# A change to a kernel

A Trainium2 kernel in Tile for eight cores. Each change is traced through the code before it is run; then its result is given, and at the end why.

## The inputs

From the reference program:

~~~python
D_MODEL = 1024
BATCH = 1
SEQ = 1024
DEPTH = 1
CHUNK = 64
Q_BLOCK = 128
SB_WIDTH = D_MODEL // 2
SB_HEAD_DIM = 64
SB_HEADS = SB_WIDTH // SB_HEAD_DIM
ML_WIDTH = D_MODEL - SB_WIDTH
ML_HEADS = 4
ML_HEAD_DIM = ML_WIDTH // ML_HEADS
MIX_WIDTH = SB_WIDTH + ML_WIDTH
CONV_WIDTH = 4
IN_SIZES = (SB_WIDTH, SB_WIDTH, SB_WIDTH, 2 * ML_WIDTH, ML_WIDTH, ML_WIDTH, ML_HEADS, ML_HEADS)
IN_WIDTH = 3 * SB_WIDTH + 4 * ML_WIDTH + 2 * ML_HEADS
PEER_HEADS = 8
PEER_NKEYS = 128
PEER_EXPERTS = PEER_NKEYS * PEER_NKEYS
PEER_TOPK = 16
PEER_QDIM = 256
PEER_HALF = PEER_QDIM // 2
PEER_TOKEN_BLOCK = 128
N_MOD = 6
EPS = 1e-6
kernel_name = "hybrid_stickbreak_mlstm_peer_adaln"
_drawn_inputs = setup_float32
def setup_float32(seed: int = 0) -> dict:
    key = jax.random.key(0)
    ks = jax.random.split(key, 20)
    nrm = jax.random.normal
    D = D_MODEL
    return {
        "x": nrm(ks[0], (BATCH, SEQ, D), jnp.float32),
        "c": nrm(ks[1], (BATCH, D), jnp.float32),
        "w_ada": nrm(ks[2], (DEPTH, D, N_MOD * D), jnp.float32) * (0.5 * D ** -0.5),
        "b_ada": nrm(ks[3], (DEPTH, N_MOD * D), jnp.float32) * 0.02,
        "g_norm1": 1.0 + 0.02 * nrm(ks[4], (DEPTH, D), jnp.float32),
        "w_in": nrm(ks[5], (DEPTH, D, IN_WIDTH), jnp.float32) * D ** -0.5,
        "b_igate": 0.1 * nrm(ks[6], (DEPTH, ML_HEADS), jnp.float32),
        "b_fgate": 3.0 + 3.0 * jax.random.uniform(ks[7], (DEPTH, ML_HEADS), jnp.float32),
        "conv_w": nrm(ks[8], (DEPTH, CONV_WIDTH, 2 * ML_WIDTH), jnp.float32) * CONV_WIDTH ** -0.5,
        "g_q_sb": 1.0 + 0.02 * nrm(ks[9], (DEPTH, SB_HEAD_DIM), jnp.float32),
        "g_k_sb": 1.0 + 0.02 * nrm(ks[10], (DEPTH, SB_HEAD_DIM), jnp.float32),
        "g_out_sb": 1.0 + 0.02 * nrm(ks[11], (DEPTH, SB_HEADS, SB_HEAD_DIM), jnp.float32),
        "g_out_ml": 1.0 + 0.02 * nrm(ks[12], (DEPTH, ML_HEADS, ML_HEAD_DIM), jnp.float32),
        "w_out": nrm(ks[13], (DEPTH, MIX_WIDTH, D), jnp.float32) * MIX_WIDTH ** -0.5,
        "g_norm2": 1.0 + 0.02 * nrm(ks[14], (DEPTH, D), jnp.float32),
        "w_q_peer": nrm(ks[15], (DEPTH, D, PEER_HEADS * PEER_QDIM), jnp.float32) * D ** -0.5,
        "sub_keys": nrm(ks[16], (DEPTH, PEER_HEADS, 2, PEER_NKEYS, PEER_HALF), jnp.float32) * PEER_HALF ** -0.5,
        "expert_u": nrm(ks[17], (DEPTH, PEER_EXPERTS, D), jnp.float32) * D ** -0.5,
        "expert_v": nrm(ks[18], (DEPTH, PEER_EXPERTS, D), jnp.float32),
    }
def setup_float32(seed=0):
    import zlib
    import numpy as np
    out = dict(_drawn_inputs(seed))
    spreads = {}
    factors = {'g_norm1': 4.454,
     'b_igate': 200.0,
     'g_q_sb': 7.626,
     'g_k_sb': 7.393,
     'g_out_sb': 50.415,
     'g_out_ml': 81.545,
     'g_norm2': 15.128}
    for name, (base, spread) in spreads.items():
        noise = np.random.default_rng([zlib.crc32(name.encode()), seed]).standard_normal(out[name].shape)
        drawn = base * np.exp(spread * noise) if base else spread * noise
        out[name] = __import__('jax').numpy.asarray(drawn.astype(out[name].dtype))
    for name, factor in factors.items():
        out[name] = (out[name] * factor).astype(out[name].dtype)
    return out
def setup_inputs():
    return {k: jnp.asarray(v).astype(jnp.bfloat16) for k, v in setup_float32(0).items()}
~~~

## The kernel

This version passes the check below. Parts that the changes do not touch are left out, as marked.

~~~python
from concourse import mybir
import concourse.bass as bass
from concourse.kernels.custom_comms.mesh import (
    tile_mesh_allgather_device,
    tile_mesh_alltoall_device,
)
RG = [list(range(8))]
BF = mybir.dt.bfloat16
F32 = mybir.dt.float32
I32 = mybir.dt.int32
AF = mybir.ActivationFunctionType
ALU = mybir.AluOpType
AX = mybir.AxisListType
EPS = 1e-6
P = 128
def input_shard_spec():
    A = ("core_a", "core_b", "hbm")
    return {
        "b_igate": (None, ("core_a", "core_b")),
        "b_fgate": (None, ("core_a", "core_b")),
        "g_out_sb": (None, A, None),
        "g_out_ml": (None, ("core_a", "core_b"), "hbm"),
        "expert_u": (None, A, None),
        "expert_v": (None, A, None),
    }
def kernel(tc, ins, outs):
    nc = tc.nc
    V, S, G, T = nc.vector, nc.scalar, nc.gpsimd, nc.tensor
# ... lines 29 to 31 left out
    def dbg(name, ap):
        if dbg_list is None or name not in dbg_list:
            return
        d = nc.dram_tensor(name, list(ap.shape), ap.dtype)
        nc.sync.dma_start(out=d[tuple(slice(None) for _ in ap.shape)], in_=ap)
    pidv = nc.vector.partition_id()
    ET = mybir.EngineType
    es = ExitStack()
    with es:
        ps = es.enter_context(tc.psum_pool(name="ps", bufs=1))
        def mm_tile(shape, dt=F32, tag="mm", bufs=3):
            return ps.tile(shape, dt, name=tag, tag=tag, bufs=bufs)
        p0 = es.enter_context(tc.sbuf_pool(name="p0", bufs=1, side="left"))
        identF = p0.tile([P, P], F32, name="identF")
        G.memset(identF[:], 1.0)
        G.affine_select(identF[:], identF[:], pattern=[[-1, P]], compare_op=ALU.is_equal, fill=0.0, base=0, channel_multiplier=1)
        ident = p0.tile([P, P], BF, name="ident")
        G.tensor_copy(ident[:], identF[:])
        onesB = p0.tile([P, P], BF, name="onesB")
        G.memset(onesB[:], 1.0)
        UT = p0.tile([P, 8, 2048], BF, name="UT")
        skT = p0.tile([P, 16, P], BF, name="skT")
        modc1 = p0.tile([P, 8, 2], F32, name="modc1")
        modc2 = p0.tile([P, 8, 4], F32, name="modc2")
        x1T = p0.tile([P, 8, P], F32, name="x1T")
        cols = p0.tile([P, 40], F32, name="cols")
        er = es.enter_context(ExitStack())
        ea = es.enter_context(ExitStack())
        pe_ = ea.enter_context(tc.sbuf_pool(name="pea", bufs=1, side="right"))
        xT = pe_.tile([P, 8, 1024], BF, name="xT")
        WA = pe_.tile([P, 8, 386], BF, name="WA")
        WB = pe_.tile([P, 8, 256], BF, name="WB")
        WAh = pe_.tile([P, 8, 386], BF, name="WAh")
        WAl = pe_.tile([P, 8, 128], BF, name="WAl")
        WBh = pe_.tile([P, 8, 256], BF, name="WBh")
        e1 = ea.enter_context(ExitStack())
        p1 = e1.enter_context(tc.sbuf_pool(name="pea1", bufs=1, side="right"))
        stA = p1.tile([16, P], BF, name="stA")
        stD = p1.tile([7, P], BF, name="stD")
        stB = p1.tile([15, P], BF, name="stB")
        stC = p1.tile([1, P], BF, name="stC")
        wada1 = p1.tile([P, 8, 256], BF, name="wada1")
        wada2 = p1.tile([P, 8, 512], BF, name="wada2")
        xn = p1.tile([P, 8, 1024], BF, name="xn")
        dma = nc.sync.dma_start
        r8 = lambda a: a.rearrange("o (k p) -> (o k) p", p=P)
        dma(out=stA[0:8, :], in_=r8(ins["c"]))
        dma(out=stA[8:16, :], in_=r8(ins["g_norm1"]))
# ... lines 80 to 82 left out
        dma(out=wada1[:], in_=wav[:, :, ds(pid * 256, 256)])
        dma(out=stD[0:2, :], in_=r8(ins["b_ada"][:, ds(pid * 256, 256)]))
        dma(out=stD[2:6, :], in_=r8(ins["b_ada"][:, ds(pid * 512 + 2048, 512)]))
        dma(out=stD[6:7, 0:64], in_=ins["g_out_sb"][0])
        dma(out=stD[6:7, 64:128], in_=ins["g_out_ml"][0])
# ... lines 88 to 90 left out
        dma(out=xn[:, 0:2], in_=xv[:, 0:2])
        dma(out=WA[:, :, 0:64], in_=wv_[:, :, ds(pid * 64, 64)])
        ms1 = es.enter_context(ExitStack())
        ms1.enter_context(tc.manual_schedule(engines={ET.PE, ET.DVE, ET.Activation}))
# ... lines 95 to 97 left out
        sc_e = p1.tile([P, 8], F32, name="sc_e")
# ... lines 99 to 101 left out
        cs = p1.tile([P, 8, 2], BF, name="cs")
        V.tensor_copy(cs[:, :, 0], sc_e[:])
        V.tensor_tensor(cs[:, :, 1], sc_e[:], cs[:, :, 0], op=ALU.subtract)
        pm = mm_tile([P, 2, 2], tag="ml", bufs=2)
# ... lines 106 to 108 left out
        tpd = mm_tile([P, 7], BF, tag="ut", bufs=1)
        T.transpose(tpd[:], stD[:], ident[0:7, 0:7])
        V.tensor_copy(cols[:, 16:23], tpd[:])
        ml1 = p1.tile([P, 2], F32, name="ml1")
# ... lines 113 to 115 left out
        mod1 = modc1[:].rearrange("p r f -> p (r f)")
        mod2 = modc2[:].rearrange("p r f -> p (r f)")
        g1_ = ml1[0:1, 0:1]
        bif = p0.tile([P, 2], BF, name="bif")
        gqk = p0.tile([P, 2, 64], BF, name="gqk")
        V.tensor_copy(WA[0:1, 0, 64:384:64], g1_.to_broadcast([1, 5]))
        V.tensor_copy(WA[0:1, 0, 384:386], g1_.to_broadcast([1, 2]))
        V.tensor_copy(xn[0:1, 2::2, 0:1], g1_.unsqueeze(1).to_broadcast([1, 3, 1]))
        V.tensor_copy(WB[0:1, 0, 0:129:128], g1_.to_broadcast([1, 2]))
        V.tensor_copy(wada2[0:1, 0, 0:1], g1_)
        V.tensor_copy(bif[0:1, 0:2], g1_.to_broadcast([1, 2]))
        V.tensor_copy(gqk[0:1, :, 0:1], g1_.unsqueeze(1).to_broadcast([1, 2, 1]))
        V.tensor_copy(stB[0:1, 0:1], g1_)
        V.tensor_copy(stC[0:1, 0:1], g1_)
        srcs = [
            (64, 64, pid * 64 + 512),
            (128, 64, pid * 64 + 1024),
            (192, 64, pid * 64 + 3072),
# ... lines 134 to 138 left out
        for o, n, s_ in srcs:
            dma(out=WA[:, :, o : o + n], in_=wv_[:, :, ds(s_, n)])
        for a in range(1, 4):
            dma(out=xn[:, 2 * a : 2 * a + 2], in_=xv[:, 2 * a : 2 * a + 2])
            if a == 1:
                dma(out=bif[:, 0:1], in_=ins["b_igate"][0].partition_broadcast(P))
                dma(out=bif[:, 1:2], in_=ins["b_fgate"][0].partition_broadcast(P))
                dma(out=gqk[:, 0], in_=ins["g_q_sb"][0].partition_broadcast(P))
                dma(out=gqk[:, 1], in_=ins["g_k_sb"][0].partition_broadcast(P))
                dma(out=stB[0:4, :], in_=ins["conv_w"][0][:, ds(hd * P, P)])
                dma(out=stB[4:8, :], in_=ins["conv_w"][0][:, ds(hd * P + 512, P)])
                dma(out=stB[8:15, :], in_=ins["g_norm2"][:, 0:896].rearrange("o (k p) -> (o k) p", p=P))
                dma(out=stC[:], in_=ins["g_norm2"][:, 896:1024])
        dma(out=WB[:, :, 0:128], in_=wv_[:, :, ds(hd * P + 1536, P)])
        dma(out=WB[:, :, 128:256], in_=wv_[:, :, ds(hd * P + 2048, P)])
        dma(out=wada2[:], in_=wav[:, :, ds(pid * 512 + 2048, 512)])
        negh = p0.tile([P, 16], F32, name="negh")
        G.memset(negh[:], -0.5)
        rstd = p0.tile([P, 8], F32, name="rstd")
        ss = p1.tile([P, 8], F32, name="ss")
        junk = p1.tile([P, 1024], BF, name="junk")
        def x_square(t):
            S.activation(junk[:], xn[:, t], AF.Square, accum_out=ss[:, t : t + 1])
        def x_rstd(t):
            s2 = slice(t - 1, t + 1)
            G.tensor_scalar(ss[:, s2], ss[:, s2], 1.0 / 1024, EPS, op0=ALU.mult, op1=ALU.add)
            G.tensor_tensor(rstd[:, s2], ss[:, s2], negh[:, s2], op=ALU.pow)
        def x_transpose(t):
            tx = mm_tile([P, 8, P], BF, tag=("tp", "ut")[t % 2], bufs=1)
            for k in range(8):
                T.transpose(tx[:, k], xn[:, t, k * P : (k + 1) * P], ident[:])
            V.tensor_copy(xT[:, :, t * P : (t + 1) * P], tx[:])
# ... lines 171 to 174 left out
        A1 = p1.tile([P, 8], F32, name="A1")
# ... lines 176 to 178 left out
        sh1 = p1.tile([P, 8], BF, name="sh1")
# ... lines 180 to 182 left out
        bA = pe_.tile([P, 386], F32, name="bA")
        def shift_row():
            pb = mm_tile([P, 386], tag="ml", bufs=2)
            for k in range(8):
                T.matmul(pb[:], lhsT=sh1[:, k : k + 1].to_broadcast([P, P]), rhs=WA[:, k], start=(k == 0), stop=(k == 7))
            S.copy(bA[:], pb[:])
        def shift_gates():
            V.tensor_tensor(bA[:, 384:386], bA[:, 384:386], bif[:], op=ALU.add)
        eb = es.enter_context(ExitStack())
        pPr = eb.enter_context(tc.sbuf_pool(name="ppr", bufs=1, side="left"))
        qkA = pPr.tile([P, 8, 2, 64], F32, name="qkA")
        vv = pPr.tile([P, 8, 257], BF, name="vv")
        G.memset(vv[:, :, 256:257], 1.0)
        vifA = pPr.tile([P, 8, 2], F32, name="vifA")
        u = pPr.tile([P, 2, 1027], BF, name="u")
        G.memset(u[:, :, 0:3], 0.0)
        mS = pPr.tile([P, P], BF, name="mS")
        G.affine_select(mS[:], onesB[:], pattern=[[1, P]], compare_op=ALU.is_gt, fill=0.0, base=0, channel_multiplier=-1)
        ntri = pPr.tile([P, P], BF, name="ntri")
        nones = pPr.tile([P, P], BF, name="nones")
        G.memset(nones[:], -1.0)
        G.affine_select(ntri[:], nones[:], pattern=[[-1, P]], compare_op=ALU.is_gt, fill=0.0, base=0, channel_multiplier=1)
        nid = pPr.tile([P, P], BF, name="nid")
        G.affine_select(nid[:], nones[:], pattern=[[-1, P]], compare_op=ALU.is_equal, fill=0.0, base=0, channel_multiplier=1)
        mneg = pPr.tile([P, P], F32, name="mneg")
        G.memset(mneg[:], 0.0)
        G.affine_select(mneg[:], mneg[:], pattern=[[1, P]], compare_op=ALU.is_ge, fill=-1e30, base=0, channel_multiplier=-1)
        utri = pPr.tile([P, P], BF, name="utri")
        G.affine_select(utri[:], onesB[:], pattern=[[1, P]], compare_op=ALU.is_ge, fill=0.0, base=0, channel_multiplier=-1)
        M4 = pPr.tile([P, 2, 2, P], BF, name="M4")
# ... lines 213 to 217 left out
        sp = pPr.tile([P, base[4]], BF, name="sp")
        spn = pPr.tile([P, base[4]], BF, name="spn")
        wT = spn
        def pair(tile, q, m):
            return tile[:, base[q] + 512 * m : base[q] + 512 * (m + 1)]
        Q1 = pPr.tile([P, 8, 2, 64], BF, name="Q1", tag="b2", bufs=3)
        Q2 = pPr.tile([P, 8, 2, 64], BF, name="Q2", tag="b2", bufs=3)
        K1 = pPr.tile([P, 8, 2, 64], BF, name="K1", tag="b2", bufs=3)
        QKT = pPr.tile([P, 3, 1024], BF, name="QKT")
        rqk = pPr.tile([P, 8, 2], F32, name="rqk")
        gg = p0.tile([P, 64], F32, name="gg")
        def proj_a(t):
            pp = mm_tile([P, 386])
            for k in range(8):
                T.matmul(pp[:], lhsT=xT[:, k, t * P : (t + 1) * P], rhs=WAh[:, k], start=(k == 0), stop=False, skip_group_check=True)
            for k in range(8):
                T.matmul(pp[:, 0:128], lhsT=xT[:, k, t * P : (t + 1) * P], rhs=WAl[:, k], start=False, stop=(k == 7), skip_group_check=True)
            return pp
        def extract_a(t, pp):
            r = rstd[:, t : t + 1]
            V.scalar_tensor_tensor(qkA[:, t].rearrange("p a d -> p (a d)"), pp[:, 0:128], r, bA[:, 0:128], op0=ALU.mult, op1=ALU.add)
            V.scalar_tensor_tensor(vv[:, t, 0:256], pp[:, 128:384], r, bA[:, 128:384], op0=ALU.mult, op1=ALU.add)
            V.scalar_tensor_tensor(vifA[:, t], pp[:, 384:386], r, bA[:, 384:386], op0=ALU.mult, op1=ALU.add)
        def sb_stat(t):
            for a in range(2):
                jq = pPr.tile([P, 64], F32, name="jq", tag="jq", bufs=2)
                S.activation(jq[:], qkA[:, t, a], AF.Square, accum_out=rqk[:, t, a : a + 1])
            G.tensor_scalar(rqk[:, t], rqk[:, t], 1.0 / 64, EPS, op0=ALU.mult, op1=ALU.add)
            G.tensor_tensor(rqk[:, t], rqk[:, t], negh[:, 0:2], op=ALU.pow)
        def sb_norm(t):
            qn = pPr.tile([P, 64], F32, name="qn", tag="qn", bufs=2)
            V.scalar_tensor_tensor(qn[:], qkA[:, t, 0], rqk[:, t, 0:1], gg[:], op0=ALU.mult, op1=ALU.mult)
            S.activation(K1[:, t, 0], qkA[:, t, 1], AF.Copy, scale=rqk[:, t, 1:2])
            S.copy(Q1[:, t], qn[:].unsqueeze(1).to_broadcast([P, 2, 64]))
            V.scalar_tensor_tensor(K1[:, t, 1], qkA[:, t, 1], rqk[:, t, 1:2], K1[:, t, 0], op0=ALU.mult, op1=ALU.subtract)
            V.tensor_tensor(Q2[:, t], qn[:].unsqueeze(1).to_broadcast([P, 2, 64]), Q1[:, t], op=ALU.subtract)
        def sb_transpose(q):
            tq = mm_tile([P, 3, 2, P], BF, tag="tp", bufs=1)
            for a in range(2):
                for i, src in enumerate((Q1, Q2, K1)):
                    T.transpose(tq[:, i, a], src[:, 2 * q + a].rearrange("p a d -> p (a d)"), ident[:])
            V.tensor_copy(QKT[:, :, 256 * q : 256 * (q + 1)], tq[:].rearrange("p i a t -> p i (a t)"))
        def sb_z(q):
            sl = slice(256 * q, 256 * (q + 1))
            for m in range(q, -1, -1):
                pz = mm_tile([P, 2, 256], tag="ml", bufs=2)
                for a in range(2):
                    i = 2 * m + a
                    T.matmul(pz[:, a], lhsT=QKT[:, 2, i * P : (i + 1) * P], rhs=QKT[:, 0, sl], start=True, stop=False)
                    T.matmul(pz[:, a], lhsT=QKT[:, 2, i * P : (i + 1) * P], rhs=QKT[:, 1, sl], start=False, stop=True)
                pzf = pz[:].rearrange("p a t -> p (a t)")
                S.activation(pair(sp, q, m), pzf, AF.Softplus)
                spl = S.activation(pair(spn, q, m), pzf, AF.Softplus, scale=-1.0)
                if m == q:
                    V.tensor_tensor(pair(sp, q, m), pair(sp, q, m), M4[:].rearrange("p a b t -> p (a b t)"), op=ALU.mult)
            return spl
        def split(col8, name):
            hl = pPr.tile([P, 2, 8], BF, name=name)
            V.tensor_copy(hl[:, 0], col8)
            V.tensor_tensor(hl[:, 1], col8, hl[:, 0], op=ALU.subtract)
            return hl
        def rows(hl, evac):
            for h in range(2):
                pr = mm_tile([P, 4, P], tag="py", bufs=1)
                for t in range(4):
                    for a in range(2):
                        T.matmul(pr[:, t], lhsT=hl[:, a, h * 4 + t : h * 4 + t + 1].to_broadcast([P, P]), rhs=ident[:], start=(a == 0), stop=(a == 1))
                evac(h, pr[:].rearrange("p a b -> p (a b)"))
        pps = {0: proj_a(0)}
        shift_row()
        x_transpose(2)
# ... lines 289 to 321 left out
        ms1.close()
        tpb2 = mm_tile([P, 18], BF, tag="py", bufs=1)
        T.transpose(tpb2[:, 0:15], stB[:], ident[0:15, 0:15])
        T.transpose(tpb2[:, 16:17], stC[:], ident[0:1, 0:1])
        V.tensor_copy(cols[:, 24:39], tpb2[:, 0:15])
        V.tensor_copy(cols[:, 39:40], tpb2[:, 16:17])
        sb_norm(3)
        sb_stat(4)
        sb_transpose(1)
        sb_z(0)
        sb_norm(4)
        extract_a(5, proj_a(5))
        sb_stat(5)
        sb_norm(5)
        sb_z(1)
        sb_transpose(2)
# ... lines 338 to 343 left out
        lfn = pPr.tile([P, 8], F32, name="lfn")
        S.activation(lfn[:], vifA[:, :, 1], AF.Softplus, scale=-1.0)
        sb_transpose(3)
        sb_z(2)
        dgc = pPr.tile([P, 8, P], BF, name="dgc")
        for j in range(8):
            G.tensor_scalar(dgc[:, j], ident[:], cols[:, 24 + j : 25 + j], None, op0=ALU.mult)
        Lr = pPr.tile([P, 1024], F32, name="Lr", tag="Lr")
        Cn = pPr.tile([P, 1024], F32, name="Cn")
        Mr = pPr.tile([P, 1024], F32, name="Mr")
        lfh = split(lfn[:], "lfh")
        igh = split(vifA[:, :, 0], "igh")
        rows(lfh, lambda h, pr: S.copy(Lr[:, h * 512 : (h + 1) * 512], pr))
        pfx = pPr.tile([P, 8], F32, name="pfx")
        V.tensor_tensor_scan(pfx[:], lfn[:], lfn[:], 0.0, op0=ALU.add, op1=ALU.max)
        V.tensor_tensor(pfx[:], pfx[:], lfn[:], op=ALU.subtract)
        pfh = split(pfx[:], "pfh")
        pcn = mm_tile([P, 8], tag="py", bufs=1)
        for a in range(2):
            T.matmul(pcn[:], lhsT=utri[:], rhs=lfh[:, a], start=(a == 0), stop=False)
        for a in range(2):
            T.matmul(pcn[:], lhsT=onesB[:], rhs=pfh[:, a], start=False, stop=(a == 1))
        cnc = pPr.tile([P, 8], F32, name="cnc")
        V.tensor_copy(cnc[:], pcn[:])
        gc = pPr.tile([P, 8], F32, name="gc")
        V.tensor_tensor(gc[:], cnc[:], vifA[:, :, 0], op=ALU.add)
        V.tensor_tensor_scan(Cn[:], Lr[:], Lr[:], 0.0, op0=ALU.add, op1=ALU.max)
        gr = pPr.tile([P, 1024], F32, name="gr", tag="Lr")
        rows(igh, lambda h, pr: V.tensor_tensor(gr[:, h * 512 : (h + 1) * 512], pr, Cn[:, h * 512 : (h + 1) * 512], op=ALU.add))
        V.tensor_tensor_scan(Mr[:], gr[:], gr[:], 0.0, op0=ALU.max, op1=ALU.max)
        Mv = Mr[:].rearrange("p (t n) -> p t n", n=P)
        Mend = Mv[:, :, P - 1]
        one1 = pPr.tile([1, 1], F32, name="one1")
        G.memset(one1[:], 1.0)
        pM = mm_tile([P, 8], tag="py", bufs=1)
        for t in range(8):
            T.matmul(pM[:, t : t + 1], lhsT=Mr[0:1, t * P : (t + 1) * P], rhs=one1[:], start=True, stop=True)
        em = pPr.tile([P, 8], F32, name="em")
        V.tensor_tensor(em[:], cnc[:], pM[:], op=ALU.subtract)
        D = pPr.tile([P, 8, P], F32, name="D", tag="s1k", bufs=2)
        V.tensor_tensor(D[:], mneg[:].unsqueeze(1).to_broadcast([P, 8, P]), Mv, op=ALU.subtract)
        wi = pPr.tile([P, 7, P], F32, name="wi", tag="s1k", bufs=2)
        V.tensor_tensor(wi[:], Mend[:, 0:7].unsqueeze(2).to_broadcast([P, 7, P]), Mv[:, 1:8], op=ALU.subtract)
        kw = pPr.tile([P, 8], F32, name="kw")
        V.tensor_tensor(kw[:], gc[:], Mend, op=ALU.subtract)
        dc = pPr.tile([P, 7], F32, name="dc")
        V.tensor_tensor(dc[:], Mend[:, 0:7], Mend[:, 1:8], op=ALU.subtract)
        spl = sb_z(3)
        rrow = pe_.tile([P, 1024], F32, name="rrow")
        rsh = split(rstd[:], "rsh")
        rows(rsh, lambda h, pr: S.copy(rrow[:, h * 512 : (h + 1) * 512], pr))
        for k in range(8):
            S.activation(WBh[:, k], WB[:, k], AF.Copy, scale=A1[:, k : k + 1])
        pb2 = mm_tile([P, 2])
        for f in range(2):
            for k in range(8):
                T.matmul(pb2[:, f : f + 1], lhsT=WB[:, k, f * P : (f + 1) * P], rhs=sh1[:, k : k + 1], start=(k == 0), stop=(k == 7))
        bB = pe_.tile([P, 2], F32, name="bB")
        V.tensor_copy(bB[:], pb2[:])
        for f in (1, 0):
            for h in range(2):
                pp = mm_tile([P, 512])
                for k in range(8):
                    T.matmul(pp[:], lhsT=WBh[:, k, f * P : (f + 1) * P], rhs=xT[:, k, h * 512 : (h + 1) * 512], start=(k == 0), stop=(k == 7))
                tmp = pPr.tile([P, 512], F32, name="ctmp", tag="ctmp", bufs=2)
                V.tensor_tensor(tmp[:], pp[:], rrow[:, h * 512 : (h + 1) * 512], op=ALU.mult)
                V.tensor_scalar(u[:, f, 3 + h * 512 : 3 + (h + 1) * 512], tmp[:], bB[:, f : f + 1], None, op0=ALU.add)
        xTo = p0.tile([P, 8, P], BF, name="xTo")
        V.tensor_copy(xTo[:], xT[:, :, ds(pidv * P, P)])
        pm2 = mm_tile([P, 4, 2])
        for q in range(4):
            for k in range(8):
                T.matmul(pm2[:, q, :], lhsT=wada2[:, k, q * P : (q + 1) * P], rhs=cs[:, k, :], start=(k == 0), stop=(k == 7))
        ml2 = p0.tile([P, 4], F32, name="ml2")
        V.tensor_reduce(ml2[:], pm2[:], axis=AX.X, op=ALU.add)
        V.tensor_tensor(ml2[:], ml2[:], cols[:, 18:22], op=ALU.add)
        tile_mesh_allgather_device(tc, modc2[:], ml2[:], "R p f -> S p R f", replica_groups=RG)
        A2 = p0.tile([P, 8], F32, name="A2")
        V.scalar_tensor_tensor(A2[:], mod2[:, 16:24], 1.0, cols[:, 32:40], op0=ALU.add, op1=ALU.mult)
        ea.close()
        pR2 = er.enter_context(tc.sbuf_pool(name="pr2", bufs=1, side="right", reuse_waits="tile"))
        wo = pR2.tile([P, 8, 1024], BF, name="wo")
        wq = pR2.tile([P, 8, 2048], BF, name="wq")
        skn = pR2.tile([P, 16, P], BF, name="skn")
        pB = eb.enter_context(tc.sbuf_pool(name="pb", bufs=1, side="left", reuse_waits="tile"))
        wov = ins["w_out"][0]
        wqv = ins["w_q_peer"][0].rearrange("(k p) n -> p k n", p=P)
        uv = ins["expert_u"][0].rearrange("(i p) d -> p i d", p=P)
        uns = {}
        def u_load(i):
            uns[i] = pR2.tile([P, 1024], BF, name="un", tag="un", bufs=4)
            dma(out=uns[i][:], in_=uv[:, i])
        def u_rest(a, b, tags=("ut",)):
            for i in range(a, b):
                if i < 16:
                    if i not in uns:
                        u_load(i)
                    src, dst = uns[i][:], UT[:, :, i * P : (i + 1) * P]
                else:
                    src, dst = skn[:].rearrange("p a b -> p (a b)")[:, (i - 16) * 1024 : (i - 15) * 1024], skT[:, (i - 16) * 8 : (i - 15) * 8]
                tu = mm_tile([P, 8, P], BF, tag=tags[i % len(tags)], bufs=1)
                for k in range(8):
                    T.transpose(tu[:, k], src[:, k * P : (k + 1) * P], ident[:])
                (V.tensor_copy if i % 2 == 0 else S.copy)(dst, tu[:])
        for i in range(4):
            u_load(i)
        dma(out=wo[0:64], in_=wov[0:512].rearrange("(r p) n -> p r n", p=64))
        dma(out=wo[64:128], in_=wov[512:1024].rearrange("(r p) n -> p r n", p=64))
        with tc.issue_after(spl.ins):
            S.activation(em[:], em[:], AF.Exp)
# ... lines 454 to 458 left out
            wva = pB.tile([P, 8, 129], BF, name="wva")
            V.tensor_tensor(wva[:], vv[:, :, 128:257], kw[:].unsqueeze(2).to_broadcast([P, 8, 129]), op=ALU.mult)
            th1 = pB.tile([P, 8, 64], F32, name="th1")
            S.activation(th1[:], vv[:, :, 64:128], AF.Tanh, scale=0.5)
        qk = pB.tile([P, 2, 1024], BF, name="qk")
        for f in (1, 0):
            for h in range(2):
# ... lines 466 to 468 left out
                th = pPr.tile([P, 512], F32, name="th", tag="ctmp", bufs=2)
# ... lines 470 to 472 left out
        kn = pPr.tile([P, 8, P], BF, name="kn", tag="b2", bufs=3)
# ... lines 474 to 477 left out
        SCL = 0.25 * 128 ** -0.5
        qi = pB.tile([P, 7, P], BF, name="qi")
        V.scalar_tensor_tensor(qi[:], qk[:, 0, 128:1024].rearrange("p (t n) -> p t n", n=P), SCL, wi[:], op0=ALU.mult, op1=ALU.mult)
        Pm = pPr.tile([P, 8, P], BF, name="Pm", tag="b2", bufs=3)
        for h in range(2):
            pS = mm_tile([P, 4, P], tag="ml", bufs=2)
# ... lines 484 to 487 left out
        Cs = pB.tile([P, 7, 129], F32, name="Cs")
        Cb = pB.tile([P, 7, 129], BF, name="Cb")
        for g in (0, 3, 6):
            n = min(3, 7 - g)
            pU = mm_tile([P, n, 129], tag="ml", bufs=2)
# ... lines 493 to 500 left out
        nO = pB.tile([P, 8, 64], F32, name="nO")
        den = pB.tile([P, 8], F32, name="den")
        sn = pB.tile([P, 8], F32, name="sn")
        for g in (0, 3, 6):
            n = min(3, 8 - g)
            pn = mm_tile([P, n, 129], tag="ml", bufs=2)
# ... lines 507 to 513 left out
            hh = pB.tile([P, 3, P], F32, name="hh", tag="hh", bufs=3)
            V.tensor_tensor(hh[:, 0:n], pn[:, :, 0:128], den[:, g : g + n].unsqueeze(2).to_broadcast([P, n, P]), op=ALU.mult)
            G.tensor_copy(nO[:, g : g + n], hh[:, 0:n, 0:64])
            hj = pB.tile([P, 3, P], F32, name="hj", tag="hh", bufs=3)
# ... lines 518 to 521 left out
        mixN = pPr.tile([P, 8, P], BF, name="mixN", tag="b2", bufs=3)
        V.scalar_tensor_tensor(th1[:], th1[:], 1.0, nO[:], op0=ALU.add, op1=ALU.mult)
        V.tensor_tensor(mixN[:, :, 64:128], th1[:], sn[:].unsqueeze(2).to_broadcast([P, 8, 64]), op=ALU.mult)
        py = mm_tile([P, 8, 64], tag="py", bufs=1)
        ysq = pB.tile([P, 64], F32, name="ysq")
        ry = pB.tile([P, 8], F32, name="ry")
        tm = mm_tile([P, 8, P], BF, tag="tp", bufs=1)
        mixT = pPr.tile([P, 8, P], BF, name="mixT", tag="b2", bufs=3)
        for q in range(4):
            R = None
            for m in range(q, -1, -1):
# ... lines 533 to 544 left out
                if m:
                    Rn = pB.tile([P, 256], BF, name="Rn", tag="Rn", bufs=4)
# ... lines 547 to 549 left out
                    R = Rn
# ... lines 551 to 562 left out
        mixR = pPr.tile([P, 8, P], BF, name="mixR", tag="b2", bufs=3)
        tile_mesh_alltoall_device(tc, mixR[:], mixT[:], replica_groups=RG)
        u_rest(0, 10)
        dma(out=skn[:], in_=ins["sub_keys"][0].rearrange("h p n c -> n (h p) c"))
# ... lines 567 to 570 left out
        epsc = p0.tile([P, 1], F32, name="epsc")
        G.memset(epsc[:], EPS)
        tc.keep_in_program_order(S.preload_act_table_set("natural_log_exp_and_others"))
        xsq = pPr.tile([P, 8, P], BF, name="xsq", tag="b2", bufs=3)
        x1A = pPr.tile([P, 8, P], F32, name="x1A", tag="s1k", bufs=2)
        pq = mm_tile([P, P], tag="ml", bufs=2)
# ... lines 577 to 587 left out
        r2 = pB.tile([P, P], F32, name="r2")
        S.activation(r2[:], pq[:], AF.Ln, scale=1.0 / 1024, bias=epsc[:])
        S.activation(r2[:], r2[:], AF.Exp, scale=-0.5)
        h2T = p0.tile([P, 8, P], BF, name="h2T")
# ... lines 592 to 602 left out
        eb.close()
        pC = es.enter_context(tc.sbuf_pool(name="pc", bufs=1, side="left", reuse_waits="tile"))
        hall = pC.tile([P, 8, 8, P], BF, name="hall")
        tile_mesh_allgather_device(
            tc, hall[:].rearrange("p r k t -> p r (k t)"), h2T[:].rearrange("p k t -> p (k t)"), "R p f -> S p R f", replica_groups=RG
        )
        act = pC.tile([P, 16, 1024], BF, name="act")
        TB = 16
        iob = pC.tile([P, P, TB], BF, name="iob")
        G.iota(iob[:], pattern=[[1, P], [0, TB]], base=0, channel_multiplier=0, allow_small_or_imprecise_dtypes=True)
        g2bc = pC.tile([P, 1024], F32, name="g2bc")
        x1r = pC.tile([P, 8, P], BF, name="x1r")
        tr = pC.tile([P, 3, P], BF, name="tr")
        g2h = pC.tile([P, 2, 8], BF, name="g2h")
        V.tensor_copy(g2h[:, 0], mod2[:, 24:32])
        V.tensor_tensor(g2h[:, 1], mod2[:, 24:32], g2h[:, 0], op=ALU.subtract)
        qT = pC.tile([P, 16, P], BF, name="qT")
# ... lines 620 to 626 left out
        er.close()
        pG = es.enter_context(tc.sbuf_pool(name="pg", bufs=1, side="right", reuse_waits="tile"))
        Vw = pG.tile([P, 16, 1024], BF, name="Vw")
        vv = ins["expert_v"][0].rearrange("(i p) d -> p i d", p=P)
        for i in range(16):
            dma(out=Vw[:, i], in_=vv[:, i])
        Gr = pG.tile([P, 8, 8, 16, 16], BF, name="Gr")
        et = es.enter_context(ExitStack())
        pT = et.enter_context(tc.sbuf_pool(name="pt", bufs=1, side="left", reuse_waits="tile"))
        io7 = pT.tile([P, 4, P], I32, name="io7")
        G.iota(io7[:], pattern=[[0, 4], [1, P]], base=0, channel_multiplier=0)
        sc = pT.tile([P, 16, P], F32, name="sc")
        for h in range(4):
            pq4 = mm_tile([P, 4, P], tag="ml", bufs=2)
# ... lines 641 to 648 left out
        ts = pT.tile([P, 16, 16], F32, name="ts")
# ... lines 650 to 653 left out
        tid = pT.tile([P, 16, 16], I32, name="tid")
        V.tensor_scalar(tid[:], ts[:].bitcast(I32), 127, None, op0=ALU.bitwise_and)
        tidv = tid[:].rearrange("p (h a) k -> p h a k", a=2)
        tih = pT.tile([P, 8, 16], I32, name="tih")
        V.tensor_scalar(tih[:], tidv[:, :, 0], 7, None, op0=ALU.logical_shift_left)
        tdf = pT.tile([P, 16, 16], F32, name="tdf")
        V.tensor_tensor(tdf[:], ts[:], ts[:, :, 0:1].to_broadcast([P, 16, 16]), op=ALU.subtract)
        tdv = tdf[:].rearrange("p (h a) k -> p h a k", a=2)
        t0 = pT.tile([P, 8, 16], F32, name="t0")
        V.tensor_scalar(t0[:], tdv[:, :, 0], -0.25, None, op0=ALU.add)
        NC = 54
        cd = pT.tile([P, 8, NC], F32, name="cd")
        pl = pT.tile([P, 8, NC], I32, name="pl")
# ... lines 667 to 682 left out
        bs = pT.tile([P, 8, 16], F32, name="bs")
# ... lines 684 to 687 left out
        sel = pT.tile([P, 2, 128], I32, name="sel")
        bsi = bs[:].rearrange("p a b -> p (a b)").bitcast(I32)
        V.tensor_scalar(sel[:, 1], bsi, 127, None, op0=ALU.bitwise_and)
        V.tensor_scalar(sel[:, 0], bsi, 16383, 7, op0=ALU.bitwise_and, op1=ALU.logical_shift_right)
        trip = pT.tile([P, 3, 128], BF, name="trip")
        V.tensor_copy(trip[:, 0:2], sel[:])
        ex = pT.tile([P, 8, 16], F32, name="ex")
        V.tensor_tensor(ex[:], bs[:], bs[:, :, 0:1].to_broadcast([P, 8, 16]), op=ALU.subtract)
        exs = pT.tile([P, 8], F32, name="exs")
        def topk_end():
            S.activation(ex[:], ex[:], AF.Exp)
            V.tensor_reduce(exs[:], ex[:], axis=AX.X, op=ALU.add)
            V.reciprocal(exs[:], exs[:])
            V.tensor_tensor(trip[:, 2].rearrange("p (h k) -> p h k", h=8), ex[:], exs[:].unsqueeze(2).to_broadcast([P, 8, 16]), op=ALU.mult)
        def dense_u(i):
            for h in range(2):
                pu = mm_tile([P, 512])
                for k in range(8):
                    T.matmul(pu[:], lhsT=UT[:, k, i * P : (i + 1) * P], rhs=hall[:, h * 4 : (h + 1) * 4, k], start=(k == 0), stop=(k == 7))
                S.activation(act[:, i, h * 512 : (h + 1) * 512], pu[:], AF.Gelu)
        with tc.manual_schedule(engines={ET.PE, ET.Activation}):
            dense_u(0)
            x1s = pT.tile([P, 8, P], BF, name="x1s")
            for h in range(2):
                pr = mm_tile([P, 4, P], tag="ml", bufs=2)
                for q in range(4):
                    for a in range(2):
                        T.matmul(pr[:, q], lhsT=g2h[:, a, h * 4 + q : h * 4 + q + 1].to_broadcast([P, P]), rhs=ident[:], start=(a == 0), stop=(a == 1))
                S.copy(g2bc[:, h * 512 : (h + 1) * 512], pr[:].rearrange("p a b -> p (a b)"))
                pr = mm_tile([P, 4, P], tag="py", bufs=1)
                for q in range(4):
                    T.transpose(pr[:, q], x1T[:, h * 4 + q], identF[:])
                S.copy(x1s[:, h * 4 : h * 4 + 4], pr[:])
                dense_u(1 + h)
            tile_mesh_alltoall_device(tc, x1r[:], x1s[:], replica_groups=RG)
            for i in range(3, 6):
                dense_u(i)
            topk_end()
            et.close()
            e3 = es.enter_context(ExitStack())
            p3 = e3.enter_context(tc.sbuf_pool(name="p3", bufs=1, side="left", reuse_waits="tile"))
            tpt = mm_tile([P, 3, P], BF, tag="tp", bufs=1)
            for i in range(3):
                T.transpose(tpt[:, i], trip[:, i], ident[:])
            V.tensor_copy(tr[:], tpt[:])
            nu = 6
            for c in range(8):
                tsl = slice(c * TB, (c + 1) * TB)
                shp = [P, P, TB]
                Ih = p3.tile([P, P, TB], BF, name="Ih", tag="Ih", bufs=2)
                V.tensor_tensor(Ih[:], iob[:], tr[:, 0, tsl].unsqueeze(1).to_broadcast(shp), op=ALU.is_equal)
                Jh = p3.tile([P, P, TB], BF, name="Jh", tag="Jh", bufs=2)
                V.tensor_tensor(Jh[:], iob[:], tr[:, 1, tsl].unsqueeze(1).to_broadcast(shp), op=ALU.is_equal)
                V.tensor_tensor(Jh[:], Jh[:], tr[:, 2, tsl].unsqueeze(1).to_broadcast(shp), op=ALU.mult)
                if c != 1:
                    dense_u(nu)
                    nu += 1
                Gs = p3.tile([P, P, TB], BF, name="Gs", tag="Gs", bufs=2)
                for b in range(TB // 4):
                    pg = mm_tile([P, 4, P], tag="ml", bufs=2)
                    for q in range(4):
                        t = b * 4 + q
                        T.matmul(pg[:, q], lhsT=Jh[:, :, t], rhs=Ih[:, :, t], start=True, stop=True)
                    S.copy(Gs[:, :, b * 4 : b * 4 + 4].rearrange("p i t -> p t i"), pg[:])
                tile_mesh_alltoall_device(
                    tc, Gr[:, c].rearrange("p r i t -> p r (i t)"), Gs[:].rearrange("p (s i) t -> p s (i t)", s=8), replica_groups=RG
                )
            while nu < 16:
                dense_u(nu)
                nu += 1
        e3.close()
        pD = es.enter_context(tc.sbuf_pool(name="pd", bufs=1, side="left", reuse_waits="tile"))
        ov = outs[0][0].rearrange("(t p) d -> p t d", p=P)
        def finish(t, rcv):
            sm = pD.tile([P, P], F32, name="sm", tag="smo", bufs=2)
            V.tensor_reduce(sm[:], rcv[:].rearrange("p r d -> p d r"), axis=AX.X, op=ALU.add)
            fin = pD.tile([P, P], BF, name="fin", tag="fin", bufs=2)
            V.tensor_tensor(fin[:], sm[:], x1r[:, t], op=ALU.add)
            og = pD.tile([P, 8, P], BF, name="og", tag="og", bufs=2)
            tile_mesh_allgather_device(tc, og[:], fin[:], "R p f -> S p R f", replica_groups=RG)
            dma(out=ov[:, t], in_=og[:].rearrange("p r d -> p (r d)"))
        def gate(t):
            for c in range(8):
                asl = act[:, :, t * P + c * TB : t * P + (c + 1) * TB]
                V.tensor_tensor(asl, asl, Gr[:, c, t], op=ALU.mult)
        with tc.manual_schedule(engines={ET.PE, ET.DVE}):
# ... lines 774 to 776 left out
            for t in range(8):
                snd = pD.tile([P, 8, P], BF, name="snd", tag="snd", bufs=2)
# ... lines 779 to 788 left out
                rcv = pD.tile([P, 8, P], BF, name="rcv", tag="rcv", bufs=2)
# ... lines 790 to 793 left out
~~~

## The check

Each version is built for the chip and then run in the instruction-level simulator with its race detector on. The run must end, and the outputs must be finite and agree with the reference within bounds. A version can fail by a data race, a semaphore race, a deadlock, NaN or inf, wrong values, a read of memory that it has not written, or a refusal by the build. The simulator fills memory that was never written with NaN and refuses most reads of bytes that still belong to an earlier tile. Tile gives a tile its slot at its first write; tiles of one tag take their slots in the order in which the code first writes them, while other ready work may be reordered; a deadlock over slots is found when the kernel is built.

## Change 1, to the kernel above

~~~diff
--- before.py
+++ after.py
@@ -56,6 +56,12 @@
         x1T = p0.tile([P, 8, P], F32, name="x1T")
         cols = p0.tile([P, 40], F32, name="cols")
         er = es.enter_context(ExitStack())
+        pU = er.enter_context(tc.sbuf_pool(name="pu", bufs=1, side="right", reuse_waits="tile"))
+        uns = {}
+        def u_tile(i):
+            uns[i] = pU.tile([P, 1024], BF, name="un", tag="un", bufs=4)
+        for i in range(4):
+            u_tile(i)
         ea = es.enter_context(ExitStack())
         pe_ = ea.enter_context(tc.sbuf_pool(name="pea", bufs=1, side="right"))
         xT = pe_.tile([P, 8, 1024], BF, name="xT")
@@ -127,6 +133,8 @@
         V.tensor_copy(gqk[0:1, :, 0:1], g1_.unsqueeze(1).to_broadcast([1, 2, 1]))
         V.tensor_copy(stB[0:1, 0:1], g1_)
         V.tensor_copy(stC[0:1, 0:1], g1_)
+        for i in range(4):
+            V.tensor_copy(uns[i][0:1, 0:1], g1_)
         srcs = [
             (64, 64, pid * 64 + 512),
             (128, 64, pid * 64 + 1024),
@@ -152,6 +160,9 @@
         dma(out=WB[:, :, 0:128], in_=wv_[:, :, ds(hd * P + 1536, P)])
         dma(out=WB[:, :, 128:256], in_=wv_[:, :, ds(hd * P + 2048, P)])
         dma(out=wada2[:], in_=wav[:, :, ds(pid * 512 + 2048, 512)])
+        uv = ins["expert_u"][0].rearrange("(i p) d -> p i d", p=P)
+        for i in range(4):
+            dma(out=uns[i][:], in_=uv[:, i])
         negh = p0.tile([P, 16], F32, name="negh")
         G.memset(negh[:], -0.5)
         rstd = p0.tile([P, 8], F32, name="rstd")
@@ -278,11 +289,11 @@
             return hl
         def rows(hl, evac):
             for h in range(2):
-                pr = mm_tile([P, 4, P], tag="py", bufs=1)
+                pr = mm_tile([P, 4, P], tag=("py", "ut")[h], bufs=1)
                 for t in range(4):
                     for a in range(2):
                         T.matmul(pr[:, t], lhsT=hl[:, a, h * 4 + t : h * 4 + t + 1].to_broadcast([P, P]), rhs=ident[:], start=(a == 0), stop=(a == 1))
-                evac(h, pr[:].rearrange("p a b -> p (a b)"))
+                evac(h, slice(h * 512, (h + 1) * 512), pr[:].rearrange("p a b -> p (a b)"))
         pps = {0: proj_a(0)}
         shift_row()
         x_transpose(2)
@@ -329,8 +340,29 @@
         sb_stat(4)
         sb_transpose(1)
         sb_z(0)
+        rrow = pe_.tile([P, 1024], F32, name="rrow")
+        rsh = split(rstd[:], "rsh")
+        rows(rsh, lambda h, sl, pr: S.copy(rrow[:, sl], pr))
+        for k in range(8):
+            S.activation(WBh[:, k], WB[:, k], AF.Copy, scale=A1[:, k : k + 1])
+        pb2 = mm_tile([P, 2], tag="py", bufs=1)
+        for f in range(2):
+            for k in range(8):
+                T.matmul(pb2[:, f : f + 1], lhsT=WB[:, k, f * P : (f + 1) * P], rhs=sh1[:, k : k + 1], start=(k == 0), stop=(k == 7))
+        bB = pe_.tile([P, 2], F32, name="bB")
+        V.tensor_copy(bB[:], pb2[:])
         sb_norm(4)
         extract_a(5, proj_a(5))
+        pm2 = mm_tile([P, 4, 2], tag="py", bufs=1)
+        for q in range(4):
+            for k in range(8):
+                T.matmul(pm2[:, q, :], lhsT=wada2[:, k, q * P : (q + 1) * P], rhs=cs[:, k, :], start=(k == 0), stop=(k == 7))
+        ml2 = p0.tile([P, 4], F32, name="ml2")
+        V.tensor_reduce(ml2[:], pm2[:], axis=AX.X, op=ALU.add)
+        V.tensor_tensor(ml2[:], ml2[:], cols[:, 18:22], op=ALU.add)
+        tile_mesh_allgather_device(tc, modc2[:], ml2[:], "R p f -> S p R f", replica_groups=RG)
+        A2 = p0.tile([P, 8], F32, name="A2")
+        V.scalar_tensor_tensor(A2[:], mod2[:, 16:24], 1.0, cols[:, 32:40], op0=ALU.add, op1=ALU.mult)
         sb_stat(5)
         sb_norm(5)
         sb_z(1)
@@ -348,12 +380,13 @@
         dgc = pPr.tile([P, 8, P], BF, name="dgc")
         for j in range(8):
             G.tensor_scalar(dgc[:, j], ident[:], cols[:, 24 + j : 25 + j], None, op0=ALU.mult)
-        Lr = pPr.tile([P, 1024], F32, name="Lr", tag="Lr")
         Cn = pPr.tile([P, 1024], F32, name="Cn")
         Mr = pPr.tile([P, 1024], F32, name="Mr")
         lfh = split(lfn[:], "lfh")
         igh = split(vifA[:, :, 0], "igh")
-        rows(lfh, lambda h, pr: S.copy(Lr[:, h * 512 : (h + 1) * 512], pr))
+        def run(dst, h, sl, src, op0):
+            V.tensor_tensor_scan(dst[:, sl], src, src, dst[:, 511:512] if h else 0.0, op0=op0, op1=ALU.max)
+        rows(lfh, lambda h, sl, pr: run(Cn, h, sl, pr, ALU.add))
         pfx = pPr.tile([P, 8], F32, name="pfx")
         V.tensor_tensor_scan(pfx[:], lfn[:], lfn[:], 0.0, op0=ALU.add, op1=ALU.max)
         V.tensor_tensor(pfx[:], pfx[:], lfn[:], op=ALU.subtract)
@@ -367,15 +400,16 @@
         V.tensor_copy(cnc[:], pcn[:])
         gc = pPr.tile([P, 8], F32, name="gc")
         V.tensor_tensor(gc[:], cnc[:], vifA[:, :, 0], op=ALU.add)
-        V.tensor_tensor_scan(Cn[:], Lr[:], Lr[:], 0.0, op0=ALU.add, op1=ALU.max)
-        gr = pPr.tile([P, 1024], F32, name="gr", tag="Lr")
-        rows(igh, lambda h, pr: V.tensor_tensor(gr[:, h * 512 : (h + 1) * 512], pr, Cn[:, h * 512 : (h + 1) * 512], op=ALU.add))
-        V.tensor_tensor_scan(Mr[:], gr[:], gr[:], 0.0, op0=ALU.max, op1=ALU.max)
+        gr = pPr.tile([P, 1024], F32, name="gr")
+        def run_max(h, sl, pr):
+            V.tensor_tensor(gr[:, sl], pr, Cn[:, sl], op=ALU.add)
+            run(Mr, h, sl, gr[:, sl], ALU.max)
+        rows(igh, run_max)
         Mv = Mr[:].rearrange("p (t n) -> p t n", n=P)
         Mend = Mv[:, :, P - 1]
         one1 = pPr.tile([1, 1], F32, name="one1")
         G.memset(one1[:], 1.0)
-        pM = mm_tile([P, 8], tag="py", bufs=1)
+        pM = mm_tile([P, 8], tag="ut", bufs=1)
         for t in range(8):
             T.matmul(pM[:, t : t + 1], lhsT=Mr[0:1, t * P : (t + 1) * P], rhs=one1[:], start=True, stop=True)
         em = pPr.tile([P, 8], F32, name="em")
@@ -389,17 +423,6 @@
         dc = pPr.tile([P, 7], F32, name="dc")
         V.tensor_tensor(dc[:], Mend[:, 0:7], Mend[:, 1:8], op=ALU.subtract)
         spl = sb_z(3)
-        rrow = pe_.tile([P, 1024], F32, name="rrow")
-        rsh = split(rstd[:], "rsh")
-        rows(rsh, lambda h, pr: S.copy(rrow[:, h * 512 : (h + 1) * 512], pr))
-        for k in range(8):
-            S.activation(WBh[:, k], WB[:, k], AF.Copy, scale=A1[:, k : k + 1])
-        pb2 = mm_tile([P, 2])
-        for f in range(2):
-            for k in range(8):
-                T.matmul(pb2[:, f : f + 1], lhsT=WB[:, k, f * P : (f + 1) * P], rhs=sh1[:, k : k + 1], start=(k == 0), stop=(k == 7))
-        bB = pe_.tile([P, 2], F32, name="bB")
-        V.tensor_copy(bB[:], pb2[:])
         for f in (1, 0):
             for h in range(2):
                 pp = mm_tile([P, 512])
@@ -410,16 +433,6 @@
                 V.tensor_scalar(u[:, f, 3 + h * 512 : 3 + (h + 1) * 512], tmp[:], bB[:, f : f + 1], None, op0=ALU.add)
         xTo = p0.tile([P, 8, P], BF, name="xTo")
         V.tensor_copy(xTo[:], xT[:, :, ds(pidv * P, P)])
-        pm2 = mm_tile([P, 4, 2])
-        for q in range(4):
-            for k in range(8):
-                T.matmul(pm2[:, q, :], lhsT=wada2[:, k, q * P : (q + 1) * P], rhs=cs[:, k, :], start=(k == 0), stop=(k == 7))
-        ml2 = p0.tile([P, 4], F32, name="ml2")
-        V.tensor_reduce(ml2[:], pm2[:], axis=AX.X, op=ALU.add)
-        V.tensor_tensor(ml2[:], ml2[:], cols[:, 18:22], op=ALU.add)
-        tile_mesh_allgather_device(tc, modc2[:], ml2[:], "R p f -> S p R f", replica_groups=RG)
-        A2 = p0.tile([P, 8], F32, name="A2")
-        V.scalar_tensor_tensor(A2[:], mod2[:, 16:24], 1.0, cols[:, 32:40], op0=ALU.add, op1=ALU.mult)
         ea.close()
         pR2 = er.enter_context(tc.sbuf_pool(name="pr2", bufs=1, side="right", reuse_waits="tile"))
         wo = pR2.tile([P, 8, 1024], BF, name="wo")
@@ -428,16 +441,12 @@
         pB = eb.enter_context(tc.sbuf_pool(name="pb", bufs=1, side="left", reuse_waits="tile"))
         wov = ins["w_out"][0]
         wqv = ins["w_q_peer"][0].rearrange("(k p) n -> p k n", p=P)
-        uv = ins["expert_u"][0].rearrange("(i p) d -> p i d", p=P)
-        uns = {}
-        def u_load(i):
-            uns[i] = pR2.tile([P, 1024], BF, name="un", tag="un", bufs=4)
-            dma(out=uns[i][:], in_=uv[:, i])
         def u_rest(a, b, tags=("ut",)):
             for i in range(a, b):
                 if i < 16:
                     if i not in uns:
-                        u_load(i)
+                        u_tile(i)
+                        dma(out=uns[i][:], in_=uv[:, i])
                     src, dst = uns[i][:], UT[:, :, i * P : (i + 1) * P]
                 else:
                     src, dst = skn[:].rearrange("p a b -> p (a b)")[:, (i - 16) * 1024 : (i - 15) * 1024], skT[:, (i - 16) * 8 : (i - 15) * 8]
@@ -445,8 +454,6 @@
                 for k in range(8):
                     T.transpose(tu[:, k], src[:, k * P : (k + 1) * P], ident[:])
                 (V.tensor_copy if i % 2 == 0 else S.copy)(dst, tu[:])
-        for i in range(4):
-            u_load(i)
         dma(out=wo[0:64], in_=wov[0:512].rearrange("(r p) n -> p r n", p=64))
         dma(out=wo[64:128], in_=wov[512:1024].rearrange("(r p) n -> p r n", p=64))
         with tc.issue_after(spl.ins):
@@ -699,12 +706,38 @@
             V.tensor_reduce(exs[:], ex[:], axis=AX.X, op=ALU.add)
             V.reciprocal(exs[:], exs[:])
             V.tensor_tensor(trip[:, 2].rearrange("p (h k) -> p h k", h=8), ex[:], exs[:].unsqueeze(2).to_broadcast([P, 8, 16]), op=ALU.mult)
-        def dense_u(i):
+        def dense_u(i, between=None):
             for h in range(2):
+                if between:
+                    between(h)
                 pu = mm_tile([P, 512])
                 for k in range(8):
                     T.matmul(pu[:], lhsT=UT[:, k, i * P : (i + 1) * P], rhs=hall[:, h * 4 : (h + 1) * 4, k], start=(k == 0), stop=(k == 7))
                 S.activation(act[:, i, h * 512 : (h + 1) * 512], pu[:], AF.Gelu)
+        Gss = {}
+        def one_hots(c):
+            tsl = slice(c * TB, (c + 1) * TB)
+            shp = [P, P, TB]
+            Ih = p3.tile([P, P, TB], BF, name="Ih", tag="Ih", bufs=2)
+            V.tensor_tensor(Ih[:], iob[:], tr[:, 0, tsl].unsqueeze(1).to_broadcast(shp), op=ALU.is_equal)
+            Jh = p3.tile([P, P, TB], BF, name="Jh", tag="Jh", bufs=2)
+            V.tensor_tensor(Jh[:], iob[:], tr[:, 1, tsl].unsqueeze(1).to_broadcast(shp), op=ALU.is_equal)
+            V.tensor_tensor(Jh[:], Jh[:], tr[:, 2, tsl].unsqueeze(1).to_broadcast(shp), op=ALU.mult)
+            return Ih, Jh
+        def gates(c, half, Ih, Jh):
+            if half == 0:
+                Gss[c] = p3.tile([P, P, TB], BF, name="Gs", tag="Gs", bufs=2)
+            Gs = Gss[c]
+            for b in (2 * half, 2 * half + 1):
+                pg = mm_tile([P, 4, P], tag="ml", bufs=2)
+                for q in range(4):
+                    t = b * 4 + q
+                    T.matmul(pg[:, q], lhsT=Jh[:, :, t], rhs=Ih[:, :, t], start=True, stop=True)
+                S.copy(Gs[:, :, b * 4 : b * 4 + 4].rearrange("p i t -> p t i"), pg[:])
+            if half:
+                tile_mesh_alltoall_device(
+                    tc, Gr[:, c].rearrange("p r i t -> p r (i t)"), Gs[:].rearrange("p (s i) t -> p s (i t)", s=8), replica_groups=RG
+                )
         with tc.manual_schedule(engines={ET.PE, ET.Activation}):
             dense_u(0)
             x1s = pT.tile([P, 8, P], BF, name="x1s")
@@ -720,9 +753,9 @@
                 S.copy(x1s[:, h * 4 : h * 4 + 4], pr[:])
                 dense_u(1 + h)
             tile_mesh_alltoall_device(tc, x1r[:], x1s[:], replica_groups=RG)
-            for i in range(3, 6):
-                dense_u(i)
+            dense_u(3)
             topk_end()
+            dense_u(4)
             et.close()
             e3 = es.enter_context(ExitStack())
             p3 = e3.enter_context(tc.sbuf_pool(name="p3", bufs=1, side="left", reuse_waits="tile"))
@@ -730,31 +763,12 @@
             for i in range(3):
                 T.transpose(tpt[:, i], trip[:, i], ident[:])
             V.tensor_copy(tr[:], tpt[:])
-            nu = 6
+            dense_u(5)
             for c in range(8):
-                tsl = slice(c * TB, (c + 1) * TB)
-                shp = [P, P, TB]
-                Ih = p3.tile([P, P, TB], BF, name="Ih", tag="Ih", bufs=2)
-                V.tensor_tensor(Ih[:], iob[:], tr[:, 0, tsl].unsqueeze(1).to_broadcast(shp), op=ALU.is_equal)
-                Jh = p3.tile([P, P, TB], BF, name="Jh", tag="Jh", bufs=2)
-                V.tensor_tensor(Jh[:], iob[:], tr[:, 1, tsl].unsqueeze(1).to_broadcast(shp), op=ALU.is_equal)
-                V.tensor_tensor(Jh[:], Jh[:], tr[:, 2, tsl].unsqueeze(1).to_broadcast(shp), op=ALU.mult)
-                if c != 1:
-                    dense_u(nu)
-                    nu += 1
-                Gs = p3.tile([P, P, TB], BF, name="Gs", tag="Gs", bufs=2)
-                for b in range(TB // 4):
-                    pg = mm_tile([P, 4, P], tag="ml", bufs=2)
-                    for q in range(4):
-                        t = b * 4 + q
-                        T.matmul(pg[:, q], lhsT=Jh[:, :, t], rhs=Ih[:, :, t], start=True, stop=True)
-                    S.copy(Gs[:, :, b * 4 : b * 4 + 4].rearrange("p i t -> p t i"), pg[:])
-                tile_mesh_alltoall_device(
-                    tc, Gr[:, c].rearrange("p r i t -> p r (i t)"), Gs[:].rearrange("p (s i) t -> p s (i t)", s=8), replica_groups=RG
-                )
-            while nu < 16:
-                dense_u(nu)
-                nu += 1
+                oh = one_hots(c)
+                dense_u(6 + c, lambda h: gates(c, h, *oh))
+            dense_u(14)
+            dense_u(15)
         e3.close()
         pD = es.enter_context(tc.sbuf_pool(name="pd", bufs=1, side="left", reuse_waits="tile"))
         ov = outs[0][0].rearrange("(t p) d -> p t d", p=P)
~~~

### Trace

1. Hunks in order.
   - Pool `pU` is opened on `er`, right side. `u_tile(i)` makes tag `un`, bufs 4, 2048 bytes each per partition. `u_tile(0..3)` is called.
   - Four one-element `V.tensor_copy` writes go to `uns[i][0:1, 0:1]`.
   - Four DMAs of `uv[:, i]` into `uns[i]` move up beside the `wada2` load.
   - `rows` alternates PSUM tags `py`/`ut` and passes a slice.
   - The `rrow`, `WBh`, `pb2`, `bB` block and the `pm2`, `ml2`, all-gather, `A2` block move up; `pb2` and `pm2` take tag `py`.
   - `Lr` goes; the scans run in halves through `run`, the first straight from `pr`. `gr` loses tag `Lr`, and `pM` takes `ut`.
   - `pR2`'s `un` tile and `u_load` go; `u_rest` calls `u_tile`.
   - `dense_u` gains `between`; `one_hots` and `gates` are split out, and the gate loop is interleaved.

2. Pool stack. The right side receives `pU`, then `pea`, then `pea1`. `ea.close()` pops `pea`, and `pR2` then lands on `pU`. `er.close()` pops `pR2`, then `pU`. The nesting is last in, first out, so the order is sound. `pU` holds 4 × 2048 = 8192 bytes.

3. First writes of `un`. Is a slot bound before use? `V.tensor_copy(uns[i][0:1, 0:1], g1_)` writes element (0, 0) of tiles 0 to 3 in SBUF, which is legal for VectorE, and four tiles fit four slots. `dma(out=uns[i][:], ...)` then overwrites the whole tile, ordered by the tracked write-after-write. `uns[0..3]` are wholly written before a transpose reads them.

4. `rows` and PSUM tags. Tags are `mm` 3, `ml` 2, `ut` 1, `py` 1, `tp` 1, which is 8 banks. A `[P, 4, P]` F32 tile is 2048 bytes, one bank. Trip h=0 takes `py` and h=1 takes `ut`; each is evacuated before its tag is written again. `pM` on `ut` is read by `em`'s subtraction before `ut` returns. No cycle follows from these lines.

5. Moved block. `rsh` reads all of `rstd`, and `sh1` and `A1` are defined above. The lines that complete `rstd` are left out. `WB` and `wada2` are loaded earlier, and `cs` is in `p1`, still open. `A2` reads `cols[:, 32:40]`; `V.tensor_copy(cols[:, 24:39], ...)` and the copy to `cols[:, 39:40]` come earlier in the same stretch. `modc2` is filled by the all-gather just above `A2`. Those bytes have writers.

6. Scans in halves. `run(Cn, h, sl, pr, ALU.add)` becomes `V.tensor_tensor_scan(dst[:, sl], src, src, ...)` with `src` a view of the PSUM tile, used as both tensor inputs. Before, `S.copy(Lr[...], pr)` moved the row to SBUF and the scan read `Lr` twice. Is that operand pair legal? The Trainium skill, in PSUM — Partial Sum Buffer, says that a VectorE instruction may take at most one tensor input from PSUM, and that the second of two is read as zeros with no error from the chip. For values, h=0 with add then max gives max(state + lf, 0) instead of max(state + lf, lf). `lfn` is a Softplus, hence non-negative, so both forms equal the running sum. For h=1 the start `dst[:, 511:512]` is the last element of the first half, so the sum continues. The values would survive, yet the operand breaks a hardware rule; whether the builder checks it is not shown.

7. `run_max`. `gr[:, sl]` is written from one PSUM input and one SBUF input, then scanned from SBUF twice. The carry is `Mr[:, 511:512]`. This half is legal, and max continues correctly.

8. `u_rest` and the name `pU`. Which object does `u_tile` use when it runs? `u_tile` is a nested function, so `pU` is looked up in `kernel`'s scope at call time. The first four calls follow the pool's opening and see the pool. Further down the same function body, untouched by the diff, stands:
   `for g in (0, 3, 6):` ... `pU = mm_tile([P, n, 129], tag="ml", bufs=2)`.
   That loop is in `kernel` itself, not in a nested function, so it rebinds the very variable that `u_tile` closes over. After trip g=0, `pU` is a PSUM tile `[P, 3, 129]`; after g=3 again `[P, 3, 129]`; after g=6, n = min(3, 1) = 1, it is `[P, 1, 129]`.

9. Is `u_tile` called after that? `u_rest(0, 10)` follows the `mixR` all-to-all, well below the loop. Trips i=0 to 3 find `i in uns` and skip the call. Trip i=4 finds `if i not in uns`, calls `u_tile(4)`, and evaluates `pU.tile([P, 1024], BF, name="un", tag="un", bufs=4)` on a PSUM tile rather than a pool. No printed line gives tiles a pool's `tile` method, and none rebinds `pU` to the pool. The old `u_load` named `pR2`, which nothing reuses. The trace in Python stops here before any instruction runs.

10. Expert loop. `one_hots(c)` writes `Ih` and `Jh` before `gates` reads them. c=0 calls `dense_u(6, ...)`, c=4 `dense_u(10, ...)`, c=7 `dense_u(13, ...)`; 14 and 15 follow, so all of 0 to 15 run once. At half 0, `gates` makes `Gs` and fills b=0, 1; at half 1 it fills b=2, 3 and sends. `lambda h` is used within its own trip, so `c` and `oh` are current. `p3` is bound before the first call. All 16 token columns of `Gs` are written before the all-to-all.

11. Weighing. The scan with two PSUM inputs comes earlier in the trace and would either be refused or give the same sums. The rebinding of `pU` depends on no schedule: the kernel cannot be constructed past trip i=4 of `u_rest(0, 10)`. Both faults point to the build, and neither needs the simulator. The forecast is a refusal while the kernel is being built.

Verdict before the run: the build refuses it (chance of passing: 4 in 100).

### Result

The version was refused by the build.

~~~text
AssertionError: tensor_tensor_scan: data0 and data1 cannot both be in PSUM
~~~

## Trying a fix

Step 6 found this fault: `run(Cn, h, sl, pr, ALU.add)` passes the PSUM view `pr` twice, the message's data0 and data1. The second operand must lie in SBUF: `gr`, zeroed beforehand. Steps 8 and 9 found a second slip, the rebound `pU`; the pool needs its own name.

~~~diff
--- before.py
+++ after.py
@@ -57,8 +57,8 @@
         cols = p0.tile([P, 40], F32, name="cols")
         er = es.enter_context(ExitStack())
-        pU = er.enter_context(tc.sbuf_pool(name="pu", bufs=1, side="right", reuse_waits="tile"))
+        pUn = er.enter_context(tc.sbuf_pool(name="pu", bufs=1, side="right", reuse_waits="tile"))
         uns = {}
         def u_tile(i):
-            uns[i] = pU.tile([P, 1024], BF, name="un", tag="un", bufs=4)
+            uns[i] = pUn.tile([P, 1024], BF, name="un", tag="un", bufs=4)
         for i in range(4):
             u_tile(i)
@@ -382,10 +382,12 @@
             G.tensor_scalar(dgc[:, j], ident[:], cols[:, 24 + j : 25 + j], None, op0=ALU.mult)
         Cn = pPr.tile([P, 1024], F32, name="Cn")
+        gr = pPr.tile([P, 1024], F32, name="gr")
+        G.memset(gr[:], 0.0)
         Mr = pPr.tile([P, 1024], F32, name="Mr")
         lfh = split(lfn[:], "lfh")
         igh = split(vifA[:, :, 0], "igh")
-        def run(dst, h, sl, src, op0):
-            V.tensor_tensor_scan(dst[:, sl], src, src, dst[:, 511:512] if h else 0.0, op0=op0, op1=ALU.max)
-        rows(lfh, lambda h, sl, pr: run(Cn, h, sl, pr, ALU.add))
+        def run(dst, h, sl, src, low, op0):
+            V.tensor_tensor_scan(dst[:, sl], src, low, dst[:, 511:512] if h else 0.0, op0=op0, op1=ALU.max)
+        rows(lfh, lambda h, sl, pr: run(Cn, h, sl, pr, gr[:, sl], ALU.add))
         pfx = pPr.tile([P, 8], F32, name="pfx")
         V.tensor_tensor_scan(pfx[:], lfn[:], lfn[:], 0.0, op0=ALU.add, op1=ALU.max)
@@ -401,8 +403,7 @@
         gc = pPr.tile([P, 8], F32, name="gc")
         V.tensor_tensor(gc[:], cnc[:], vifA[:, :, 0], op=ALU.add)
-        gr = pPr.tile([P, 1024], F32, name="gr")
         def run_max(h, sl, pr):
             V.tensor_tensor(gr[:, sl], pr, Cn[:, sl], op=ALU.add)
-            run(Mr, h, sl, gr[:, sl], ALU.max)
+            run(Mr, h, sl, gr[:, sl], gr[:, sl], ALU.max)
         rows(igh, run_max)
         Mv = Mr[:].rearrange("p (t n) -> p t n", n=P)
~~~

Each `Cn` scan now has one PSUM input, and `max(state + lf, 0)` keeps the running sum because `lfn` is a Softplus. `gr` takes no extra bytes, and `run_max` overwrites its zeros after the scans read them. `pUn` stays the pool for `u_tile(4)` onward. The main risk is space: 8192 bytes of `un` now coexist with `pea` and `pea1`. The moved blocks and the interleaved gates are the lesser risk. Chance of passing: 80 in 100.

The patched version passed the check.

The run confirms that one PSUM input and one SBUF input are accepted and that the values hold; the patched version was not run on a chip. The patch cures the fault and keeps the halved scans without `Lr`, at the price of a Pool `memset` of `gr`. "The second operand must lie in SBUF" is too strong: the check asks only that data0 and data1 are not both in PSUM. The rename to `pUn` was not tested alone.

## Why change 1 failed

The rule is the builder's own, and the Trainium skill's PSUM page agrees: a VectorE instruction may take at most one tensor input from PSUM. Before the change, `S.copy(Lr[:, h * 512 : (h + 1) * 512], pr)` moved the row to SBUF and the scan read `Lr` twice.

The name `pU` has a rule of its own: a nested function looks a variable of `kernel` up when it is called, so a later assignment in `kernel` changes what it finds. The old `u_load` named `pR2`, which no printed line rebinds.

On a chip. The build refuses this version, so no program exists and nothing reaches a chip.

The trace in hindsight. The forecast of a refusal was right, though the last steps leaned mainly on another cause. Step 6 found the refused operands, and said of the builder's check "is not shown"; the message settles it: the builder has one.

Step 9 is false in "The trace in Python stops here": the build stops earlier, at the first `run` call, and `u_rest(0, 10)` is never reached. Its fault, the `pU` that the loop over `(0, 3, 6)` rebinds, is plain in the code, but no run reached it; the patched version names the pool `pUn` and does not have it.

Step 5 rested on left-out lines for `rstd`, as it said; the message says nothing of them, and the patched version passed with the moved block in place.

To carry over. When a change drops a PSUM-to-SBUF copy and feeds the PSUM tile straight to a two-input VectorE instruction, check that at most one tensor input is in PSUM, including the same tile passed twice.
